# A change to a kernel

A Trainium2 kernel in Tile. Each change is traced through the code before it is run; then its result is given, and at the end why.

## The inputs

From the reference program:

~~~python
D_MODEL = 1024
BATCH = 1
SEQ = 256
DEPTH = 2
CHUNK = 64
N_META = 16
EPS = 1e-6
GLA_HEADS = 4
GLA_DV = D_MODEL // 2 // GLA_HEADS
GLA_DK = GLA_DV // 2
GLA_LOWRANK = 16
GLA_TAU = 16.0
FOX_DH = 64
FOX_HEADS = D_MODEL // 2 // FOX_DH
Q_BLOCK = 128
FORGET_BIAS_INIT = 4.0
D_FF = 128 * (-(-8 * D_MODEL // (3 * 128)))
CONV_W = 3
GLA_WIDTH = GLA_HEADS * GLA_DV
FOX_WIDTH = FOX_HEADS * FOX_DH
MIX_WIDTH = GLA_WIDTH + FOX_WIDTH
IN_SIZES = (GLA_HEADS * GLA_DK, GLA_HEADS * GLA_DK, GLA_WIDTH, GLA_WIDTH, GLA_LOWRANK,
            FOX_WIDTH, FOX_WIDTH, FOX_WIDTH, FOX_HEADS)
N_IN = sum(IN_SIZES)
DEPTH_2 = 1
ATTN_HEADS = 8
ATTN_KV_HEADS = 2
ATTN_HEAD_DIM = 64
Q_PER_KV = ATTN_HEADS // ATTN_KV_HEADS
WINDOW = 128
ATTN_BLOCK = WINDOW
ATTN_WIDTH = ATTN_HEADS * ATTN_HEAD_DIM
KV_WIDTH = ATTN_KV_HEADS * ATTN_HEAD_DIM
HGRN_HEADS = 4
HGRN_KEY_DIM = 128
HGRN_VAL_DIM = 128
HGRN_WIDTH = HGRN_HEADS * HGRN_VAL_DIM
HGRN_KEY_WIDTH = HGRN_HEADS * HGRN_KEY_DIM
def setup_inputs(seed=0):
    out = dict(first_inputs(seed))
    for name, value in second_inputs(seed + 1).items():
        if name != "x":
            out[name + "_2"] = value
    return out
def setup_inputs(seed=0):
    import zlib
    import numpy as np
    out = dict(_drawn_inputs(seed))
    spreads = {}
    factors = {'gla_norm': 2.797,
     'ln1_pre_2': 4.45,
     'ln1_post_2': 8.0,
     'ln2_post_2': 36.013,
     'attn_sinks_2': 21.648,
     'attn_out_norm_2': 5.398,
     'hgrn_lb_2': 8.0,
     'hgrn_out_norm_2': 8.0,
     'b_router_group_2': 3.673,
     'b_router_expert_2': 6.757}
    for name, (base, spread) in spreads.items():
        noise = np.random.default_rng([zlib.crc32(name.encode()), seed]).standard_normal(out[name].shape)
        drawn = base * np.exp(spread * noise) if base else spread * noise
        out[name] = __import__('jax').numpy.asarray(drawn.astype(out[name].dtype))
    for name, factor in factors.items():
        out[name] = (out[name] * factor).astype(out[name].dtype)
    return out
~~~

## The kernel

This version passes the check below. Parts that the changes do not touch are left out, as marked.

~~~python
from contextlib import ExitStack
import concourse.bass as bass
import concourse.tile as tile
from concourse import mybir
from concourse._compat import with_exitstack
F32 = mybir.dt.float32
F32R = mybir.dt.float32r
BF = mybir.dt.bfloat16
I32 = mybir.dt.int32
U32 = mybir.dt.uint32
AF = mybir.ActivationFunctionType
OP = mybir.AluOpType
AX = mybir.AxisListType
PSUM = bass.MemoryType.PSUM
NEG = -1e30
NT = 272
NM = 16
EPS = 1e-6
@with_exitstack
def kernel_body(ctx: ExitStack, tc: tile.TileContext, a: dict, out: bass.AP, dump=None):
    nc = tc.nc
    ctx.enter_context(tc.manual_schedule())
    pe, act, dve, pool, sp = nc.tensor, nc.scalar, nc.vector, nc.gpsimd, nc.sync
    def sb_pool(name, side="left", scope=ctx, **kw):
        return scope.enter_context(tc.tile_pool(name=name, bufs=1, side=side, **kw))
    const = sb_pool("const")
    state = sb_pool("state")
    small = sb_pool("small")
    ring = sb_pool("ring")
    ps_scope = ctx.enter_context(ExitStack())
    ps = ps_scope.enter_context(tc.tile_pool(name="ps", bufs=1, space=PSUM))
# ... lines 32 to 35 left out
    const1 = sb_pool("const1", "right", slots_scope)
    slots = sb_pool("slots", "right", slots_scope)
    def bank(tag, bufs, shape=(128, 512), dtype=F32):
        return ps.tile(list(shape), dtype, name=tag, tag=tag, bufs=bufs)
    def mm_bank(shape=(128, NT)):
        return bank("mm", 2, shape)
    def at_bank(shape=(128, 512)):
        return bank("at", 2, shape)
    def lg_bank(shape=(128, 512)):
        return bank("lg", 2, shape)
    def slot(tag, bufs, dtype=F32, n=NT, name=None):
        return slots.tile([128, n], dtype, name=name or tag, tag=tag, bufs=bufs)
    def sm(shape, name, bufs=2, dtype=F32):
        return small.tile(list(shape), dtype, name=name, tag=name, bufs=bufs)
    RING = 5
    def raw_tile(pl=ring, bufs=RING):
        return pl.tile([128, 2048], F32, name="raw", tag="raw", bufs=bufs)
    jp = const.tile([128, 128], F32)
    pool.iota(jp, pattern=[[1, 128]], base=0, channel_multiplier=-1, allow_small_or_imprecise_dtypes=True)
    xmeta = raw_tile()[:16, :1024]
    xtok = raw_tile().rearrange("p (i d) -> p i d", i=2)
    sp.dma_start(xmeta, a["meta_tokens"])
    for i in range(2):
        sp.dma_start(xtok[:, i], a["x"][0, i * 128:(i + 1) * 128, :])
    where = {}
    groups = [["attn_norm", "b_alpha"], ["ffn_norm", "gla_norm", "fox_norm", "final_norm", "c_2", "b_ada_2"],
              ["ln1_pre_2", "ln1_post_2", "ln2_pre_2", "ln2_post_2", "attn_out_norm_2", "hgrn_lb_2",
               "hgrn_out_norm_2"]]
    vrow, vcol, nrow = [], [], []
    for g, names in enumerate(groups):
        r = slots.tile([128, NT], F32, name="vrow", tag="tmp", bufs=8)
        n = 0
        for name in names:
            v = a[name].rearrange("(k p) -> k p", p=128) if len(a[name].shape) == 1 else \
                a[name].rearrange("l (k p) -> (l k) p", p=128)
            m = v.shape[0]
            (pool if g else act).dma_start(r[n:n + m, :128], v)
            where[name] = (g, n, m)
            n += m
        vrow.append(r), nrow.append(n)
        vcol.append(const.tile([128, n], F32, name="vcol%d" % g))
    w_au = const1.tile([16, 2, 256], F32)
    act.dma_start(w_au, a["w_alpha_up"].rearrange("l r c -> r l c"))
    bfor = const.tile([128, 2], F32)
    dve.memset(bfor, 0.0)
    for g in (32, 64, 96):
        act.dma_start(bfor[g:g + 8, :], a["b_forget"].rearrange("l h -> h l"))
    W = {"q": [], "next": 0, "tiles": {}, "from": {}}
    def wsm_load(l, eng):
        wsm = slots.tile([128, 8, 128], F32, name="wsm", tag="wsm", bufs=1)
        (pool if l else dve).memset(wsm, 0.0)
        wl = a["w_in"][l].rearrange("(k p) m -> p k m", p=128)
        eng.dma_start(wsm[:, :, 0:16], wl[:, :, 1536:1552])
        eng.dma_start(wsm[:, :, 32:40], wl[:, :, 3088:3096])
        W["tiles"][l, "sm"] = wsm
    def wsm_copy(l):
        wsm = W["tiles"][l, "sm"]
        for g in (64, 96):
            dve.tensor_copy(wsm[:, :, g:g + 8], wsm[:, :, 32:40])
    wsm_load(0, sp)
    ident = const.tile([128, 128], F32)
    dve.tensor_scalar(ident, jp, 0.0, None, op0=OP.is_equal)
    invd = const.tile([128, 1], F32)
    dve.memset(invd, 1.0 / 1024)
    nhalf = const.tile([128, 16], F32)
    dve.memset(nhalf, -0.5)
    def to_cols(g):
        pt = at_bank((128, 128))
        n = nrow[g]
        pe.transpose(pt[:, 0:n], vrow[g][:n, :128], ident[:n, :n])
        act.activation(vcol[g], pt[:, :n], AF.Copy)
    def cols(name):
        g, r0, n = where[name]
        return vcol[g][:, r0:r0 + n]
    def col(name, i):
        return cols(name)[:, i:i + 1]
    def stream_add(key, shape, ap):
        W["q"].append((key, shape, ap))
    def stream_load(pl):
        if W["next"] == len(W["q"]):
            return
        key, shape, ap = W["q"][W["next"]]
        if callable(ap):
            ap = ap()
        t = raw_tile(*pl)
        n = 1
        for s in shape:
            n *= s
        v = t[:, :n]
        if len(shape) == 2:
            v = v.rearrange("p (k m) -> p k m", k=shape[0])
        sp.dma_start(v, ap)
        W["tiles"][key] = v
        W["from"][key] = pl
        W["next"] += 1
    def stream_done(key):
        del W["tiles"][key]
        stream_load(W["from"].pop(key))
    def add_cols(key, w, c0, n=256):
        stream_add(key, (w.shape[0] // 128, n), w[:, c0:c0 + n].rearrange("(k p) m -> p k m", p=128))
    P = {"seq": [], "next": 0, "out": {}, "half": [], "used": 0, "pool": 4, "cap": 1 << 30}
    LA, SPLITS = 3, 4
    def piece_add(key, half):
        P["seq"].append((key, half))
    def piece_high(limit):
        while P["next"] < min(len(P["seq"]), limit, P["cap"]):
            i = P["next"]
            key, half = P["seq"][i]
            if key[1] == "q":
                m = key[2]
                srcs = [(slice(64 * j, 64 * j + 64), W["tiles"][2, "i", j][:, :, m * 64:(m + 1) * 64])
                        for j in range(2)]
                kk = 8
            elif key[1] == "o":
                kk, v = 8, W["tiles"][key]
                v = v[:, 4 - 4 * half:8 - 4 * half] if key[0] < 2 else v[:, half]
                srcs = [(slice(0, 128), v.rearrange("p a (b c) -> p (a b) c", c=128) if key[0] < 2 else
                         v.rearrange("p (a b) -> p a b", a=8))]
            else:
                v = W["tiles"][key]
                kk = v.shape[1]
                srcs = [(slice(0, 128), v[:, :, half * 128:(half + 1) * 128])]
            wh = split.tile([128, 8, 128], F32R, name="wh", tag="wh", bufs=SPLITS)[:, :kk]
            for sl, src in srcs:
                act.activation(wh[:, :, sl], src, AF.Copy)
            P["half"].append((i, key, half, kk, srcs, wh))
            P["next"] += 1
    def piece_low():
        for i, key, half, kk, srcs, wh in P["half"]:
            wl = split.tile([128, 8, 128], F32R, name="wl", tag="wl", bufs=SPLITS)[:, :kk]
            eng = pool if i % P["pool"] == P["pool"] - 1 else dve
            for sl, src in srcs:
                eng.tensor_tensor(wl[:, :, sl], src, wh[:, :, sl].bitcast(F32), op=OP.subtract)
            P["out"][i] = (wh, wl)
            if key[1] == "q":
                if key[2] == 3:
                    stream_done((2, "i", 0)), stream_done((2, "i", 1))
            elif half == 1 and key[1] != "sm":
                stream_done(key)
        P["half"].clear()
    def piece_take(ahead=LA):
        i = P["used"]
        P["used"] += 1
        piece_high(i + ahead if ahead < LA else i + 1 + LA)
        piece_low()
        return P["out"].pop(i)
    def piece_mm(po, piece, x, ks, tsl, first, last, off=0):
        wh, wl = piece
        n = len(ks)
        for j, k in enumerate(ks):
            xh, xl = x[k]
            f, e = first and j == 0, last and j == n - 1
            pe.matmul(po, wh[:, k - off], xh[:, tsl], start=f, stop=False)
            pe.matmul(po, wh[:, k - off], xl[:, tsl], start=False, stop=False)
            pe.matmul(po, wl[:, k - off], xh[:, tsl], start=False, stop=e)
    IN_TILES = [("fv0", 2576), ("fv1", 2832), ("fq0", 1552), ("fk0", 2064), ("fq1", 1808), ("fk1", 2320),
                ("gk", 256), ("gv0", 512), ("gv1", 768), ("gq", 0), ("gr0", 1024), ("gr1", 1280)]
    w_ada = a["w_ada_2"][0]
    def add_ada(g, k):
        stream_add(("ada", g, k), (2048,), w_ada[k * 128:(k + 1) * 128, g * 2048:(g + 1) * 2048])
    for l in range(2):
        piece_add((l, "sm"), 0)
        for n, c0 in IN_TILES:
            add_cols((l, n), a["w_in"][l], c0)
            piece_add((l, n), 0), piece_add((l, n), 1)
        for j in range(4):
            add_cols((l, "o", j), a["w_out"][l], j * 256)
        for j, half in ((0, 0), (1, 0), (0, 1), (1, 1), (2, 0), (2, 1), (3, 0), (3, 1)):
            piece_add((l, "o", j), half)
        for j in range(11):
            if j < 8:
# ... lines 207 to 209 left out
            for t in "ug":
                piece_add((l, t, j), 0), piece_add((l, t, j), 1)
        for j in range(4):
            for g, (k0, kn) in enumerate(((0, 8), (8, 8), (16, 6))):
                if l == 1 and j * 3 + g < 8:
                    add_ada(2, j * 3 + g)
                add_cols((l, "d", j, g), a["w_down"][l][k0 * 128:(k0 + kn) * 128], j * 256)
                piece_add((l, "d", j, g), 0), piece_add((l, "d", j, g), 1)
    w_in2, w_out2 = a["w_in_2"][0], a["w_out_2"][0]
    for j in (5, 6, 2, 0, 1, 3, 4, 7, 8, 9, 10):
        add_cols((2, "i", j), w_in2, j * 256)
        if j == 1:
            for m in range(4):
                piece_add((2, "q", m), 0)
        elif j != 0:
            piece_add((2, "i", j), 0), piece_add((2, "i", j), 1)
    for j in range(4):
        stream_add((2, "o", j), (2, 1024), w_out2[j * 256:(j + 1) * 256].rearrange("(k p) m -> p k m", p=128))
        piece_add((2, "o", j), 0), piece_add((2, "o", j), 1)
    FIXED, WIDE = 8, 12
    GROUPS = [(x, x + 1) for x in range(0, WIDE, 2)] + [tuple(range(x, x + 4)) for x in range(WIDE, 32, 4)]
    def expert_src(n, x):
        w = a["w_exp_%s_2" % n][0]
        if x < FIXED:
            return w[x].rearrange("(k p) m -> p k m", p=128)
        def src():
            e = nc.values_load(W["order"][0:1, x - FIXED:x - FIXED + 1], engines=[mybir.EngineType.SP], min_val=FIXED,
                               max_val=31)
            return w.rearrange("e (k p) m -> e p k m", p=128)[bass.ds(e, 1)].rearrange("e p k m -> (e p) k m")
        return src
    for group in GROUPS:
        for n in ("gate", "up", "down"):
            for x in group:
                stream_add((3, n, x), (8, 256) if n != "down" else (2, 1024), expert_src(n, x))
    R1 = (ring, RING)
    for _ in range(RING - 2):
        stream_load(R1)
    hT = state.tile([128, 8, NT], F32)
    def xslot(tag):
        return xp.tile([128, NT], F32R, name=tag, tag=tag, bufs=8)
    def split_x(src, g, n=NT):
        xh, xl = xslot("xh"), xslot("xl")
        act.activation(xh[:, :n], src, AF.Copy, scale=g)
        dve.scalar_tensor_tensor(xl[:, :n], src, g, xh[:, :n].bitcast(F32), op0=OP.mult, op1=OP.subtract)
        return xh, xl
    def sq_acc(acc, src, first):
        if first:
            act.activation(acc, src, AF.Square)
        else:
            sq = slot("tmp", 8)[:, :acc.shape[1]]
            act.activation(sq, src, AF.Square)
            dve.tensor_tensor(acc, acc, sq, op=OP.add)
    def rms_cols(acc, n):
        offs = [0, 128, n - 128] if n > 256 else [0, 128]
        m = len(offs)
        pm = at_bank((128, m))
        for i, o in enumerate(offs):
            pe.matmul(pm[:, i:i + 1], acc[:, o:o + 128], invd, start=True, stop=True)
        xx, r3 = sm((128, 3), "xx"), sm((128, 3), "r3")
        dve.tensor_scalar(xx[:, :m], pm, EPS, None, op0=OP.add)
        pool.tensor_tensor(r3[:, :m], xx[:, :m], nhalf[:, :m], op=OP.pow)
        return r3, offs
    def spread(r3, offs, n):
        pr = at_bank((128, n))
        for i, o in enumerate(offs):
            pe.transpose(pr[:, o:o + 128], r3[:, i:i + 1].to_broadcast([128, 128]), ident)
        rbc = sm((128, NT), "rbc")
        act.activation(rbc[:, :n], pr, AF.Copy)
        return rbc
    to_cols(0)
    acc = slot("acc", 2)
    xs = []
    def split_low(k):
        xh, xl, sq = xs[k]
        dve.scalar_tensor_tensor(xl, hT[:, k], col("attn_norm", k), xh.bitcast(F32), op0=OP.mult, op1=OP.subtract)
        if k:
            pool.tensor_tensor(acc, acc, sq, op=OP.add)
        xs[k] = (xh, xl)
    psm = at_bank((128, NT))
    ALL = slice(0, NT)
    for k in range(8):
        pt = bank(("mm", "lg")[k % 2], 2, (128, NT))
        pe.transpose(pt[:, 0:16], xmeta[:, k * 128:(k + 1) * 128], ident[:16, :16])
        for i in range(2):
            pe.transpose(pt[:, 16 + i * 128:144 + i * 128], xtok[:, i, k * 128:(k + 1) * 128], ident)
        xh, xl = xslot("xh"), xslot("xl")
        if k % 2:
            act.activation(hT[:, k], pt, AF.Copy)
        else:
            dve.tensor_copy(hT[:, k], pt)
        act.activation(xh, hT[:, k], AF.Copy, scale=col("attn_norm", k))
        sq = slot("tmp", 8) if k else acc
        act.activation(sq, hT[:, k], AF.Square)
        xs.append((xh, xl, sq))
        if k:
            split_low(k - 1)
        if k == 3:
            wsm_copy(0)
            first = piece_take(1)
        if k >= 4:
            piece_mm(psm, first, xs, (k - 4,), ALL, k == 4, False)
    split_low(7)
    piece_high(2)
    piece_low()
    piece_mm(psm, first, xs, range(4, 8), ALL, False, True)
    for _ in range(2):
        stream_load(R1)
    identb = const.tile([128, 128], BF)
    cmask = const1.tile([128, 128], BF)
    eqs = const1.tile([128, 4, 8], F32)
    nsel = const1.tile([128, 8, 128], BF)
    ones = const1.tile([128, NT], BF)
    reset = const1.tile([128, NT], BF)
    cb = const1.tile([128, NT], BF)
    ccol = const1.tile([128, 4, 88], F32)
    ccolf = ccol.rearrange("p a b -> p (a b)")
    hgla = const.tile([128, 8], F32)
    def conv_col(l, j, c):
        o = (l * 3 + j) * 44 + c
        return ccolf[:, o:o + 1]
    def conv_bias(l, c):
        o = 264 + l * 44 + c
        return ccolf[:, o:o + 1]
    modT = const.tile([128, 48], F32)
    gains = const.tile([128, 4, 8], F32)
    shp = const.tile([128, 8, 2, 2], F32R)
    lt = const.tile([128, 5, 4], F32)
    sink = const.tile([128, 2, 8], F32)
    hgain = const.tile([128, 4], F32)
    crep = const1.tile([128, 8, 32], F32)
    ada_ps = {}
    def late_setup():
        to_cols(1), to_cols(2)
        crow = slots.tile([88, 4, 128], F32, name="crow", tag="osq", bufs=1)
# ... lines 344 to 365 left out
        pt = at_bank((128, 4, 88))
# ... lines 367 to 389 left out
    def ada_step(g, k):
        if k == 0:
            ada_ps[g] = bank("o0", 1)
        w = W["tiles"][("ada", g, k)]
        for b in range(4):
            pe.matmul(ada_ps[g][32 * b:32 * b + 32, :], crep[:, k], w[:, b * 512:(b + 1) * 512],
                      start=k == 0, stop=k == 7, skip_group_check=True)
        stream_done(("ada", g, k))
        if k == 7:
            ada_ps[g, "m"] = slots.tile([128, 512], F32, name="mods", tag="osq", bufs=1)
            act.activation(ada_ps[g, "m"], ada_ps[g], AF.Copy)
    def ada_end(g):
        m = ada_ps[g, "m"]
        pt = at_bank((128, 4, 128))
        for s_ in range(4):
            pe.transpose(pt[:, s_], m[:, s_ * 128:(s_ + 1) * 128], ident)
        dve.tensor_tensor(modT[:, g * 16:(g + 1) * 16].rearrange("p (b s) -> p s b", b=4), pt[:, :, 0:128:32],
                          cols("b_ada_2")[:, g * 16:(g + 1) * 16].rearrange("p (b s) -> p s b", b=4), op=OP.add)
    def mod(i):
        return modT[:, i * 8:(i + 1) * 8]
    live = []
    later = {}
    now = [0]
    def at(d, fn, *args, first=False):
        q = later.setdefault(now[0] + d, [])
        q.insert(0 if first else len(q), (fn, args))
    def tick(fill=True):
        now[0] += 1
        if fill:
            piece_high(P["used"] + 1 + LA)
        for fn, args in later.pop(now[0], []):
            fn(*args)
        if fill:
            piece_low()
    def flush():
        while later:
            tick(False)
    def pump(n=1):
        for _ in range(n):
            for g in list(live):
                try:
                    next(g)
                except StopIteration:
                    live.remove(g)
    def token_major(tag, chunks):
        vt = slots.tile([128, 2, 512], F32, name=tag, tag=tag, bufs=1)
        vm = slots.tile([16, 512], F32, name=tag + "m", tag=tag + "m", bufs=1)
        for i in range(2):
            p = at_bank((128, 4, 128))
            for c in range(4):
                pe.transpose(p[:, c], chunks[c][:, 16 + i * 128:144 + i * 128], ident)
            pf = p.rearrange("p a b -> p (a b)")
            if i == 0:
                act.activation(vt[:, i], pf, AF.Copy)
            else:
                dve.tensor_copy(vt[:, i], pf)
        p = at_bank((16, 4, 128))
        for c in range(4):
            pe.transpose(p[:, c], chunks[c][:, 0:16], ident)
        act.activation(vm, p.rearrange("p a b -> p (a b)"), AF.Copy)
        return vt, vm
    live.append(late_setup())
    for l in range(2):
        T0 = 0 if l == 0 else 14
        qkv = {}
        mix = [None] * 8
        def fox_v():
            qkv["fvt"] = token_major("fvt", qkv["fv"])
            yield
        def fox():
            fvt, fvm = qkv["fvt"]
            o_t = [bank("o%d" % i, 1, (128, 8, 64)) for i in range(2)]
            den = [sm((128, 8), "den%d" % i, 1) for i in range(3)]
            obs = [None] * 3
            st = {}
            def logits(j, i):
                nk = 144 + 128 * i
                t0 = 16 + 128 * i
                for p in range(2):
                    h = 2 * j + p
                    lg = lg_bank((128, nk))
                    r = slice(64 * p, 64 * p + 64)
                    pe.matmul(lg, nsel[:, h, :], cb[:, 0:nk], start=True, stop=False)
                    pe.matmul(lg[:, t0:t0 + 128], identb, cmask, start=False, stop=False)
                    pe.matmul(lg, qkv["fq"][j][r, t0:t0 + 128], qkv["fk"][j][r, 0:nk], start=False, stop=True)
                    mx = sm((128, 1), "mx", 4)
                    dve.tensor_reduce(mx, lg, axis=AX.X, op=OP.max, negate=True)
                    e = slot("tmp", 8, name="e")
                    act.activation(e[:, :nk], lg, AF.Exp, bias=mx, accum_out=den[i][:, h:h + 1])
                    st[h, i] = e
            def turn(j, i):
                for p in range(2):
# ... lines 482 to 488 left out
                    pT = slots.tile([128, 384], F32, name="pT", tag="pT", bufs=3)
# ... lines 490 to 492 left out
            def pv(j, i):
                for p in range(2):
                    h = 2 * j + p
                    pT = st.pop((h, i))
                    hs = slice(h * 64, h * 64 + 64)
                    pe.matmul(o_t[i][:, h], pT[:16, 0:128], fvm[:, hs], start=True, stop=False)
                    for b in range(i + 1):
                        pe.matmul(o_t[i][:, h], pT[:, 128 + b * 128:256 + b * 128], fvt[:, b, hs],
                                  start=False, stop=b == i)
            def norm(i):
                n = 16 if i == 2 else 128
                o = o_t[i]
                sq = slots.tile([128, 512], F32, name="osq", tag="osq", bufs=1)
# ... lines 506 to 515 left out
            def norm2(i, n, o, f):
                obs[i] = slots.tile([128, 8, 64], F32, name="ob", tag="ob", bufs=3)
                dve.tensor_tensor(obs[i][:n], o, f[:n, 3, :, None].to_broadcast([n, 8, 64]), op=OP.mult)
# ... lines 519 to 537 left out
            def meta2(e):
                pt = at_bank((16, 8, 16))
                for h in range(8):
                    pe.transpose(pt[:, h], e[:, h], ident[:16, :16])
                pm = sm((16, 8, 16), "pm", 1)
                act.activation(pm, pt, AF.Copy)
                return pm
            def meta3(pm):
                o_t[2] = lg_bank((16, 8, 64))
                for h in range(8):
                    pe.matmul(o_t[2][:, h], pm[:, h], fvm[:, h * 64:h * 64 + 64], start=True, stop=True)
            todo = [(j, i) for j in range(4) for i in (0, 1)]
            nf = {}
            def meta():
                em = meta1()
                yield
                yield
                pm = meta2(em)
                yield
                meta3(pm)
                nf[2] = norm(2)
                yield
                yield
                yield
                norm2(2, *nf[2])
# ... lines 563 to 594 left out
        def gla_k():
# ... lines 596 to 612 left out
            kdm = slots.tile([16, 256], F32, name="kdm", tag="osqm", bufs=1)
# ... lines 614 to 625 left out
        def gla_s():
# ... lines 627 to 631 left out
            S = [slot("big", 44, name="S")[:, :256].rearrange("p (a b) -> p a b", a=2) for c in range(5)]
# ... lines 633 to 651 left out
        def gla_o():
# ... lines 653 to 656 left out
            for par in range(2):
# ... lines 658 to 667 left out
                sq = slots.tile([128, 512], F32, name="osq", tag="osq", bufs=1)
                sqm = slots.tile([16, 256], F32, name="osqm", tag="osqm", bufs=1)
                act.activation(sq, po.rearrange("p a b c -> p (a b c)"), AF.Square)
                act.activation(sqm, pm.rearrange("p a b -> p (a b)"), AF.Square)
                ob = slots.tile([128, 4, 128], F32, name="gob", tag="gob", bufs=2)
                obm = slots.tile([16, 2, 128], F32, name="gobm", tag="obm", bufs=2)
# ... lines 674 to 676 left out
                pool.memset(f[:, 0], 1.0)
                dve.tensor_reduce(f[:, 0, 0:4], sq.rearrange("p (a b) -> p a b", a=4), axis=AX.X, op=OP.add)
                dve.tensor_reduce(f[:16, 0, 4:6], sqm.rearrange("p (a b) -> p a b", a=2), axis=AX.X, op=OP.add)
                dve.tensor_scalar(f[:, 0], f[:, 0], 1.0 / 128, EPS, op0=OP.mult, op1=OP.add)
                pool.tensor_tensor(f[:, 1], f[:, 0], nhalf[:, :6], op=OP.pow)
# ... lines 682 to 684 left out
                dve.tensor_tensor(obm, obm, f[:16, 1, 4:6, None].to_broadcast([16, 2, 128]), op=OP.mult)
                obs.append((ob, obm))
            qkv["gob"] = obs
            yield
        def gla_out(c):
            ob, obm = qkv["gob"][c % 2]
            pt = at_bank((128, NT))
            pe.transpose(pt[:, 0:16], obm[:, c // 2], ident[:16, :16])
            for i in range(2):
                pe.transpose(pt[:, 16 + i * 128:144 + i * 128], ob[:, i * 2 + c // 2], ident)
            t = slot("tmp", 8)
            dve.scalar_tensor_tensor(t, pt, hgla[:, l * 4 + c:l * 4 + c + 1], qkv["gr"][c], op0=OP.mult, op1=OP.mult)
            mh, ml = slot("big", 44, F32R), slot("big", 44, F32R)
            act.activation(mh, t, AF.Copy)
            at(1, lambda: dve.tensor_tensor(ml, t, mh.bitcast(F32), op=OP.subtract))
            mix[c] = (mh, ml)
        if l:
            psm = at_bank((128, NT))
            piece_mm(psm, piece_take(), xs, range(8), ALL, True, True)
        r3, offs = rms_cols(acc, NT)
        pj = {}
        zz = slots.tile([128, 3, NT], F32, name="zz", tag="gvt", bufs=1)
        ez = slots.tile([128, 3, NT], F32, name="ez", tag="fvt", bufs=1)
        def log_gates():
            gates = slot("big", 44, name="gates")
            dve.tensor_tensor(gates, psm, pj["rbc"], op=OP.mult)
            yield
            act.activation(zz[:, 2], gates, AF.Identity, bias=bfor[:, l:l + 1])
            for p in range(2):
                pz = at_bank((128, NT))
                pe.matmul(pz, w_au[:, l, p * 128:(p + 1) * 128], gates[:16], start=True, stop=True)
                act.activation(zz[:, p], pz, AF.Identity, bias=col("b_alpha", l * 2 + p))
            act.activation(ez, zz, AF.Abs)
            yield
            act.activation(ez, ez, AF.Exp, scale=-1.0)
            yield
            act.activation(ez, ez, AF.Ln, bias=1.0)
            yield
            dve.scalar_tensor_tensor(zz, zz, 0.0, ez, op0=OP.min, op1=OP.subtract)
            yield
            cs = slot("big", 44, name="cs")
            dve.tensor_tensor_scan(cs, ones, zz[:, 2], 0.0, op0=OP.mult, op1=OP.add)
            Bc = [slot("big", 44, name="Bc") for _ in range(2)]
            for p in range(2):
                dve.tensor_tensor_scan(Bc[p], reset, zz[:, p], 0.0, op0=OP.mult, op1=OP.add)
            qkv["B"] = Bc
            yield
            p1 = slot("tmp", 8, BF, name="p1")
            dve.tensor_copy(p1, cs)
            dve.tensor_copy(cb[32:40], p1[32:40])
            dve.tensor_tensor(cs, cs, p1, op=OP.subtract)
            yield
            p2 = slot("tmp", 8, BF, name="p2")
            dve.tensor_copy(p2, cs)
            dve.tensor_copy(cb[64:72], p2[64:72])
            dve.tensor_tensor(cs, cs, p2, op=OP.subtract)
            dve.tensor_copy(cb[96:104], cs[96:104])
            yield
        def gr_out(t):
            th = slot("tmp", 8, name="th")
            act.activation(th, t, AF.Tanh, scale=0.5)
            at(1, gr_out2, t, th)
        def gr_out2(t, th):
            dve.scalar_tensor_tensor(t, th, 1.0, t, op0=OP.add, op1=OP.mult)
            qkv["grn"] = qkv.get("grn", 0) + 1
        def gla_outs():
            for c in range(4):
                while "gob" not in qkv or qkv.get("grn", 0) <= c:
                    yield
                gla_out(c)
                yield
        def in_out(n, po, t):
            if n[1] == "q":
                dve.scalar_tensor_tensor(t, po, 0.125, pj["rbc"], op0=OP.mult, op1=OP.mult)
            else:
                dve.tensor_tensor(t, po, pj["rbc"], op=OP.mult)
            if n[:2] == "gr":
                gr_out(t)
        u = 0
        for n, _ in IN_TILES:
            for half in range(2):
                tick()
                po = mm_bank() if u else lg_bank((128, NT))
                piece = piece_take()
                piece_mm(po, piece, xs, range(4), ALL, True, False)
                if u >= 9:
                    pump()
                piece_mm(po, piece, xs, range(4, 8), ALL, False, True)
                if u == 0:
                    pj["rbc"] = spread(r3, offs, NT)
                    live.append(log_gates())
                t = slot("big", 44, name="pj")
                at(1, in_out, n, po, t, first=True)
                qkv.setdefault(n[:2], []).append(t)
                pump()
                for m, g in (("fv1", fox_v), ("fk0", fox), ("gk", gla_k), ("gv1", gla_s), ("gq", gla_o)):
                    if (n, half) == (m, 1):
                        at(2, lambda g=g: live.append(g()))
                u += 1
        live.append(gla_outs())
        NN = NT - T0
        TT = slice(T0, NT)
        acc = slot("acc", 2)
        xn = [None] * 8
        def out_1(m, po):
            dve.tensor_tensor(hT[:, m, T0:], hT[:, m, T0:], po, op=OP.add)
            xh, xl = xslot("xh"), xslot("xl")
            g = col("ffn_norm", l * 8 + m)
            act.activation(xh[:, :NN], hT[:, m, T0:], AF.Copy, scale=g)
            sq = acc if m == 0 else slot("tmp", 8)
            act.activation(sq[:, :NN], hT[:, m, T0:], AF.Square)
            xn[m] = xh, xl
            at(1, out_2, m, xh, xl, g, sq)
        def out_2(m, xh, xl, g, sq):
            dve.scalar_tensor_tensor(xl[:, :NN], hT[:, m, T0:], g, xh[:, :NN].bitcast(F32), op0=OP.mult,
                                     op1=OP.subtract)
            if m:
                dve.tensor_tensor(acc[:, :NN], acc[:, :NN], sq[:, :NN], op=OP.add)
# ... lines 803 to 819 left out
        xs = xn
        D0 = 0 if l == 0 else 2
        NO = NN - D0
# ... lines 823 to 825 left out
        def conv_1(po, c, st):
            if c < 22 and c % 2 == 0:
                n = "fvt" if (c // 2) % 2 else "gvt"
                st["cv"] = slots.tile([128, 4, NT], F32, name="cv", tag=n, bufs=1)
            hs = slot("tmp", 8, name="hs")
            dve.tensor_tensor(hs[:, :NN], po, fl["rbc"][:, :NN], op=OP.mult)
            t = st["cv"][:, (c // 22) * 2 + c % 2, :NO]
            act.activation(t, hs[:, D0:NN], AF.Identity, bias=conv_bias(l, c), scale=conv_col(l, 2, c))
            st[c] = t
            at(1, conv_2, hs, t, c, st)
        def conv_2(hs, t, c, st):
            for j in (1, 0):
                s = 2 - j
                if D0:
                    o, i = t, hs[:, D0 - s:NN - s]
                else:
                    o, i = t[:, s:], hs[:, 0:NO - s]
                dve.scalar_tensor_tensor(o, i, conv_col(l, j, c), o, op0=OP.mult, op1=OP.add)
            if c >= 22:
                at(1, conv_3, t, c, st)
        def conv_3(t, c, st):
            act.activation(t, t, AF.Silu)
            at(1, conv_4, t, c, st)
        def conv_4(g, c, st):
            u = st.pop(c - 22)
            dve.tensor_tensor(u, u, g, op=OP.mult)
            mh, ml = slot("big", 44, F32R), slot("big", 44, F32R)
            act.activation(mh[:, :NO], u, AF.Copy)
            hid.append((mh, ml))
            at(1, lambda: dve.tensor_tensor(ml[:, :NO], u, mh[:, :NO].bitcast(F32), op=OP.subtract))
# ... lines 856 to 878 left out
        acc, acc2 = slot("acc", 2), None
        xs = []
# ... lines 881 to 889 left out
        def down_1(m, po):
# ... lines 891 to 905 left out
            at(1, down_2, m, xh, xl, g, n, src, sq)
        def down_2(m, xh, xl, g, n, src, sq):
            dve.scalar_tensor_tensor(xl[:, :n], src, g, xh[:, :n].bitcast(F32), op0=OP.mult, op1=OP.subtract)
            if m:
                for s_, ac in zip(sq, (acc, acc2)):
                    dve.tensor_tensor(ac[:, :NO], ac[:, :NO], s_[:, :NO], op=OP.add)
# ... lines 912 to 934 left out
    for n, ac in enumerate((acc, acc2)):
# ... lines 936 to 945 left out
    for _ in range(N2):
# ... lines 947 to 951 left out
    def c1(tag, bufs, shape=(256,), dtype=F32, pl=t2):
        return pl.tile([128] + list(shape), dtype, name=tag, tag=tag, bufs=bufs)
    def q4(name):
        return t2.tile([128, 4, 256], F32, name=name, tag="q4", bufs=6)
    xv = hT[:, :, 16:].rearrange("p k (i d) -> p i k d", i=2)
    wrg = keep.tile([128, 8, 64], F32, name="wrg")
    lrow = keep.tile([128, 64], F32, name="lrow")
    it = keep.tile([128, 2, 64], F32, name="it")
    before = keep.tile([128, 128], BF, name="before")
    onesb = keep.tile([128, 128], BF, name="onesb")
# ... lines 962 to 968 left out
    def w2k(name):
        return c1("w2k", 4, (512,), F32, t2l)
# ... lines 971 to 1006 left out
        dve.tensor_scalar(before, jp, 0.0, None, op0=OP.is_gt)
# ... lines 1008 to 1025 left out
        pt = at_bank((128, 64))
        for k in range(8):
            pe.matmul(pt, mod(3)[:, k:k + 1].to_broadcast([128, 128]), wr[:, k], start=k == 0, stop=k == 7)
        dve.tensor_tensor(lrow, pt, br, op=OP.add)
        dve.tensor_tensor(wrg, wr, gains[:, 2, :, None].to_broadcast([128, 8, 64]), op=OP.mult)
        yield
    H = {}
    def gates():
        F = H["F"]
        B, LF, EB, EMB = [q4(n) for n in ("hb", "lf", "eb", "emb")]
# ... lines 1036 to 1085 left out
    def head(h):
        ih = H.pop(("ih", h))
        pt = at_bank((128, 2, 128))
# ... lines 1089 to 1100 left out
        S = q4("S").rearrange("p a b -> p (a b)")[:, :896].rearrange("p (c b) -> p c b", c=7)
# ... lines 1102 to 1155 left out
        po = [bank("o%d" % i, 1, (128, 8, 64)) for i in range(2)]
# ... lines 1157 to 1190 left out
        def pv(i, j):
            pT = st.pop((i, j))
            for g in range(2):
                for b in range(i + 1):
                    pe.matmul(po[i][:, 4 * g + j], pT[:, g, b], sv[:, b, 64 * g:64 * g + 64], start=b == 0, stop=b == i)
# ... lines 1196 to 1230 left out
    def swa_out(c):
        pt = at_bank((128, 256))
        for i in range(2):
            pe.transpose(pt[:, i * 128:(i + 1) * 128], H["on"][i][:, c * 128:(c + 1) * 128], ident)
        if c < 1:
            mh, ml = [c1("mx", 2, (256,), F32R, t2l) for _ in range(2)]
        else:
            mh, ml = xslot("xh"), xslot("xl")
        g = col("attn_out_norm_2", c)
        act.activation(mh[:, A2], pt, AF.Copy, scale=g)
        dve.scalar_tensor_tensor(ml[:, A2], pt, g, mh[:, A2].bitcast(F32), op0=OP.mult, op1=OP.subtract)
        mix2[c] = (mh, ml)
    rb = {}
    def silu2(th, t, dst, kind, h):
        dve.scalar_tensor_tensor(dst, th[:, A2], 1.0, t[:, A2], op0=OP.add, op1=OP.mult)
        if kind == "h":
            dve.scalar_tensor_tensor(dst, dst, 0.5, H["EB"][:, h], op0=OP.mult, op1=OP.mult)
        H[kind, h, "done"] = 1
    def proj_out(kind, h, po):
# ... lines 1250 to 1255 left out
        if kind == "f":
            if "F" not in H:
                H["F"] = q4("f")
            F = H["F"][:, h]
# ... lines 1260 to 1286 left out
    def values(vT):
        pt = at_bank((128, 2, 128))
        for i in range(2):
            pe.transpose(pt[:, i], vT[:, i * 128:(i + 1) * 128], ident)
        H["sv"] = c1("sv", 1, (2, 128))
        act.activation(H["sv"], pt, AF.Copy)
# ... lines 1293 to 1299 left out
        po = (lg_bank if u < 2 else mm_bank)((128, 258))
# ... lines 1301 to 1308 left out
        at(1, proj_out, kind, h, po, first=u != 1)
# ... lines 1310 to 1315 left out
    def out_mm(k, i, piece):
        wh, wl = [w.rearrange("p (d a) b -> p d (a b)", d=2) for w in piece]
        mh, ml = mix2[k]
        ti = slice(i * 128, (i + 1) * 128)
        for x, w in ((mh, wh), (mh, wl), (ml, wh)):
            for d in range(2):
                pe.matmul(pm[i][d], x[:, ti], w[:, d], start=k == 0 and x is mh and w is wh,
                          stop=k == 7 and x is ml, skip_group_check=True)
# ... lines 1324 to 1344 left out
    for _ in range(N2B):
        stream_load((ring2b, N2B))
    ss = sm((128, 2, 8), "ss", 1)
    x3T = sb_pool("t2e", "right", t2l_scope).tile([128, 8, 256], F32, name="x3T")
    pl = [bank("o%d" % i, 1, (128, 64)) for i in range(2)]
    lgt = keep.tile([128, 2, 64], F32, name="lgt")
    tt = {}
    def post_1(i):
        for d in range(2):
            tt[i, d] = w2k("tt")
        for d in range(2):
            e = d if i else 1 - d
            sq = c1("sq", 2, (512,), F32, t2l)
            act.activation(sq, pm[i][d], AF.Square, accum_out=ss[:, i, d:d + 1])
            dve.tensor_tensor(tt[i, e], pm[i][e], arow[:, 4 * e:4 * e + 4].rearrange("p a b -> p (a b)"), op=OP.mult)
        dve.tensor_tensor(ss[:, i, 2:3], ss[:, i, 0:1], ss[:, i, 1:2], op=OP.add)
        dve.tensor_scalar(ss[:, i, 2:3], ss[:, i, 2:3], 1.0 / 1024, EPS, op0=OP.mult, op1=OP.add)
        pool.tensor_tensor(ss[:, i, 3:4], ss[:, i, 2:3], nhalf[:, :1], op=OP.pow)
    def post_2(i):
        for d in range(2):
            xd = xv[:, i, 4 * d:4 * d + 4]
            dve.scalar_tensor_tensor(xd, tt[i, d].rearrange("p (a b) -> p a b", a=4), ss[:, i, 3:4], xd, op0=OP.mult,
                                     op1=OP.add)
    def post_2b(i):
        for d in range(2):
            xd = xv[:, i, 4 * d:4 * d + 4]
            pt = at_bank((128, 4, 128))
            for c in range(4):
                pe.transpose(pt[:, c], xv[:, i, 4 * d + c], ident)
            act.activation(x3T[:, 4 * d:4 * d + 4, i * 128:(i + 1) * 128], pt, AF.Copy)
            sq = c1("sq", 2, (512,), F32, t2l)
            act.activation(sq.rearrange("p (a b) -> p a b", a=4), xd, AF.Square, accum_out=ss[:, i, 4 + d:5 + d])
    def post_3(i):
        dve.tensor_tensor(ss[:, i, 6:7], ss[:, i, 4:5], ss[:, i, 5:6], op=OP.add)
        dve.tensor_scalar(ss[:, i, 6:7], ss[:, i, 6:7], 1.0 / 1024, EPS, op0=OP.mult, op1=OP.add)
        pool.tensor_tensor(ss[:, i, 7:8], ss[:, i, 6:7], nhalf[:, :1], op=OP.pow)
        for k in range(8):
            for h in range(2):
                t = i * 128 + h * 64
                pe.matmul(pl[i][64 * h:64 * h + 64], x3T[:, k, t:t + 64], wrg[:, k], start=k == 0, stop=k == 7,
                          skip_group_check=True)
# ... lines 1386 to 1408 left out
    p3 = ctx.enter_context(tc.tile_pool(name="p3", bufs=1, space=PSUM))
    for _ in range(N3):
        stream_load((ring3, N3))
    def c3(tag, bufs, shape, dtype=F32):
        return t3.tile([128] + list(shape), dtype, name=tag, tag=tag, bufs=bufs)
    def b3(tag, bufs, shape=(512,)):
        return p3.tile([128] + list(shape), F32, name=tag, tag=tag, bufs=bufs)
# ... lines 1416 to 1422 left out
    def parts(i):
        h, z, f = [t[:, i].rearrange("p (a b) -> p a b", a=8) for t in (hh, hl, hf)]
        act.activation(h, xv[:, i], AF.Copy, scale=ss[:, i, 7:8])
        act.activation(f, xv[:, i], AF.Copy, scale=ss[:, i, 7:8])
        pool.tensor_tensor(z, f, h.bitcast(F32), op=OP.subtract)
# ... lines 1428 to 1447 left out
    PQ, XG, PT, WS, YG = {}, {}, {}, {}, {}
    BATCHES = [GROUPS[b:b + 2] for b in range(0, len(GROUPS), 2)]
    def xg_tile(b):
        return c3("xg%d" % (b % 2), 1, (8, 256))
    def onehots(b):
        n, m = sum(len(g) for g in BATCHES[b]), 128 // len(BATCHES[b][0])
        x0 = BATCHES[b][0][0]
        PQ[b] = c3("P", 2, (2, 256), F32R)
        ps_ = (pos if x0 < FIXED else posA)[:, :, x0:x0 + n]
        for i in range(2):
            dve.tensor_tensor(PQ[b][:, i, :n * m].rearrange("p (a b) -> p a b", a=n),
                              it[:, 1:2, 0:m].to_broadcast([128, n, m]), ps_[:, i, :, None].to_broadcast([128, n, m]),
                              op=OP.is_equal)
        XG[b] = xg_tile(b)
# ... lines 1462 to 1483 left out
        pt = b3("g", 1, (256 + 2 * n,))
# ... lines 1485 to 1499 left out
        for c0, n in ((0, "gate"), (256, "up")):
# ... lines 1501 to 1503 left out
                              W["tiles"][3, n, x][:, k], start=k == 0, stop=k == 7, skip_group_check=True)
# ... lines 1505 to 1512 left out
    def down_1(sg):
        pt = b3("dn", 2, (2, 128))
        for f in range(2):
            pe.transpose(pt[:, f], sg[:, f * 128:(f + 1) * 128], ident)
        hm = c3("hm", 1, (2, 128))
        dve.tensor_copy(hm, pt)
        return hm
# ... lines 1520 to 1527 left out
                    pe.matmul(pd[r], hm[:, f, r], W["tiles"][3, "down", x][:, f, d * 512:(d + 1) * 512], start=f == 0,
                              stop=f == 1, skip_group_check=True)
# ... lines 1530 to 1535 left out
    LAST = len(GROUPS) - 1
    def scatter(p):
        parts = YG.pop(p)
        for i in range(2):
            for n, part in enumerate(parts):
                for d in range(2):
                    pe.matmul(y[i][d], PT[p][:, i * 128:(i + 1) * 128], part[:, d * 512:(d + 1) * 512],
                              start=False, stop=p == LAST and n == 1, skip_group_check=True)
        del PT[p]
# ... lines 1545 to 1567 left out
    NV = 32 - FIXED
# ... lines 1569 to 1581 left out
    def over_both(o, hot, v):
        for j in range(2):
            dve.tensor_tensor(t4[:, j], hot[:, j], v[:, j, :, None].to_broadcast([128, 2, 32]), op=OP.mult)
        dve.tensor_tensor(o, t4[:, 0], t4[:, 1], op=OP.add)
    def two_parts(c, w):
        dve.tensor_copy(w2[:, :, c, 0], w[:, :, c])
        dve.tensor_tensor(w2[:, :, c, 1], w[:, :, c], w2[:, :, c, 0].bitcast(F32), op=OP.subtract)
# ... lines 1589 to 1593 left out
    cmp = [t3.tile([128, NV, NV], F32, name="cmp", tag=t, bufs=1) for t in ("yl", "yh")]
# ... lines 1595 to 1625 left out
    def most_over(mx):
        pt = b3("g", 1, (128,))
        pe.transpose(pt[0:1, :], mx, ident)
        dve.tensor_reduce(over[0:1], pt[0:1, :], axis=AX.X, op=OP.max)
    def dense():
        h2T = t3.tile([128, 8, 256], F32, name="h2T", tag="xg0", bufs=1)
        for k in range(8):
            z = t3.tile([128, 2, 128], F32, name="z", tag="sg", bufs=1)
# ... lines 1634 to 1645 left out
        with tc.For_i(0, 32, 1) as e:
# ... lines 1647 to 1649 left out
            for n, c0 in (("gate", 0), ("up", 256)):
                for f in range(2):
                    w = t3.tile([128, 4, 256], F32, name="wfb", tag=("yh", "yl")[f], bufs=1)
# ... lines 1653 to 1659 left out
            wd = [t3.tile([128, 1024], F32, name="wd%d" % f, tag=("yh", "yl")[f], bufs=1) for f in range(2)]
# ... lines 1661 to 1676 left out
    DENSE = 6
    for p in range(len(GROUPS)):
# ... lines 1679 to 1691 left out
        if p == LAST - 1:
            gbrow = t3.tile([128, 8, 128], F32, name="gbrow", tag="xg0", bufs=1)
# ... lines 1694 to 1709 left out
    fin = t3.tile([128, 4, 512], F32, name="fin", tag="xg1", bufs=1)
    for i in range(2):
        for d in range(2):
            act.activation(fin[:, d], y[i][d], AF.Square, accum_out=ss[:, i, d:d + 1])
            tt[i, d] = t3.tile([128, 512], F32, name="of", tag="P", bufs=2) if i == 0 else fin[:, 2 + d]
# ... lines 1715 to 1724 left out
_INS = ["x", "meta_tokens", "attn_norm", "w_in", "w_alpha_up", "b_alpha", "b_forget", "gla_norm", "fox_norm", "w_out",
# ... lines 1726 to 1729 left out
def kernel(**inputs):
# ... lines 1731 to 1735 left out
    for name in _INS:
        v = np.ascontiguousarray(inputs[name])
        arrays[f"in_{name}_dram"] = v
        aps[name] = nc.dram_tensor(f"in_{name}_dram", v.shape, mybir.dt.from_np(v.dtype), kind="ExternalInput").ap()
    out = nc.dram_tensor("out_0_dram", (1, 256, 1024), F32, kind="ExternalOutput").ap()
# ... lines 1741 to 1745 left out
~~~

## The check

Each version is built for the chip and then run in the instruction-level simulator with its race detector on. The run must end, and the outputs must be finite and agree with the reference within bounds. A version can fail by a data race, a semaphore race, a deadlock, NaN or inf, wrong values, a read of memory that it has not written, or a refusal by the build. The simulator fills memory that was never written with NaN and refuses most reads of bytes that still belong to an earlier tile. Tile gives a tile its slot at its first write; tiles of one tag take their slots in the order in which the code first writes them, while other ready work may be reordered; a deadlock over slots is found when the kernel is built. The race detector takes semaphore waits and drains, with what follows from them, as order. Queue order serves between TensorE's matmuls and transposes, except in the row-tile case below; on another engine it does not order a compute instruction's write after an earlier compute instruction's read, whatever the distance. It also counts as data races, when nothing orders them, two engines on one PSUM bank and 32-partition quadrant, reads included; two matmuls from different row tiles of one tiling mode into one bank and quadrant; and two Pool instructions in which different Q7 cores both read or both write the same 16 partitions, the cores being counted from each operand's start partition. A wait on an engine's compute instruction covers its earlier compute instructions. Most reads of SBUF or PSUM bytes last written under another tensor's name are refused, padding included.

## Change 1, to the kernel above

~~~diff
--- before.py
+++ after.py
@@ -54,9 +54,9 @@
     pool.iota(jp, pattern=[[1, 128]], base=0, channel_multiplier=-1, allow_small_or_imprecise_dtypes=True)
     xmeta = raw_tile()[:16, :1024]
     xtok = raw_tile().rearrange("p (i d) -> p i d", i=2)
-    sp.dma_start(xmeta, a["meta_tokens"])
     for i in range(2):
         sp.dma_start(xtok[:, i], a["x"][0, i * 128:(i + 1) * 128, :])
+    sp.dma_start(xmeta, a["meta_tokens"])
     where = {}
     groups = [["attn_norm", "b_alpha"], ["ffn_norm", "gla_norm", "fox_norm", "final_norm", "c_2", "b_ada_2"],
               ["ln1_pre_2", "ln1_post_2", "ln2_pre_2", "ln2_post_2", "attn_out_norm_2", "hgrn_lb_2",
@@ -80,6 +80,8 @@
     dve.memset(bfor, 0.0)
     for g in (32, 64, 96):
         act.dma_start(bfor[g:g + 8, :], a["b_forget"].rearrange("l h -> h l"))
+    ready = const.tile([128, 1], F32)
+    act.activation(ready, bfor[:, 0:1], AF.Copy)
     W = {"q": [], "next": 0, "tiles": {}, "from": {}}
     def wsm_load(l, eng):
         wsm = slots.tile([128, 8, 128], F32, name="wsm", tag="wsm", bufs=1)
@@ -92,7 +94,6 @@
         wsm = W["tiles"][l, "sm"]
         for g in (64, 96):
             dve.tensor_copy(wsm[:, :, g:g + 8], wsm[:, :, 32:40])
-    wsm_load(0, sp)
     ident = const.tile([128, 128], F32)
     dve.tensor_scalar(ident, jp, 0.0, None, op0=OP.is_equal)
     invd = const.tile([128, 1], F32)
@@ -124,7 +125,11 @@
         v = t[:, :n]
         if len(shape) == 2:
             v = v.rearrange("p (k m) -> p k m", k=shape[0])
-        sp.dma_start(v, ap)
+        if W["next"]:
+            sp.dma_start(v, ap)
+        else:
+            for h in (slice(0, 128), slice(128, 256)):
+                sp.dma_start(v[:, :, h], ap[:, :, h])
         W["tiles"][key] = v
         W["from"][key] = pl
         W["next"] += 1
@@ -194,10 +199,15 @@
     def add_ada(g, k):
         stream_add(("ada", g, k), (2048,), w_ada[k * 128:(k + 1) * 128, g * 2048:(g + 1) * 2048])
     for l in range(2):
-        piece_add((l, "sm"), 0)
-        for n, c0 in IN_TILES:
+        if l:
+            piece_add((l, "sm"), 0)
+        for i, (n, c0) in enumerate(IN_TILES):
             add_cols((l, n), a["w_in"][l], c0)
             piece_add((l, n), 0), piece_add((l, n), 1)
+            if l == 0 and i == 0:
+                add_after = len(P["seq"])
+        if l == 0:
+            P["seq"].insert(add_after + 1, ((l, "sm"), 0))
         for j in range(4):
             add_cols((l, "o", j), a["w_out"][l], j * 256)
         for j, half in ((0, 0), (1, 0), (0, 1), (1, 1), (2, 0), (2, 1), (3, 0), (3, 1)):
@@ -242,8 +252,11 @@
             for x in group:
                 stream_add((3, n, x), (8, 256) if n != "down" else (2, 1024), expert_src(n, x))
     R1 = (ring, RING)
-    for _ in range(RING - 2):
+    for i in range(RING - 2):
         stream_load(R1)
+        if i == 0:
+            wsm_load(0, sp)
+            wsm_copy(0)
     hT = state.tile([128, 8, NT], F32)
     def xslot(tag):
         return xp.tile([128, NT], F32R, name=tag, tag=tag, bufs=8)
@@ -278,42 +291,40 @@
         return rbc
     to_cols(0)
     acc = slot("acc", 2)
+    ALL = slice(0, NT)
     xs = []
     def split_low(k):
-        xh, xl, sq = xs[k]
+        xh, xl = xs[k]
         dve.scalar_tensor_tensor(xl, hT[:, k], col("attn_norm", k), xh.bitcast(F32), op0=OP.mult, op1=OP.subtract)
-        if k:
-            pool.tensor_tensor(acc, acc, sq, op=OP.add)
-        xs[k] = (xh, xl)
-    psm = at_bank((128, NT))
-    ALL = slice(0, NT)
     for k in range(8):
-        pt = bank(("mm", "lg")[k % 2], 2, (128, NT))
-        pe.transpose(pt[:, 0:16], xmeta[:, k * 128:(k + 1) * 128], ident[:16, :16])
+        pt = bank(("mm", "lg", "at")[k % 3], 2, (128, NT))
         for i in range(2):
             pe.transpose(pt[:, 16 + i * 128:144 + i * 128], xtok[:, i, k * 128:(k + 1) * 128], ident)
+        pe.transpose(pt[:, 0:16], xmeta[:, k * 128:(k + 1) * 128], ident[:16, :16])
         xh, xl = xslot("xh"), xslot("xl")
         if k % 2:
             act.activation(hT[:, k], pt, AF.Copy)
         else:
             dve.tensor_copy(hT[:, k], pt)
         act.activation(xh, hT[:, k], AF.Copy, scale=col("attn_norm", k))
-        sq = slot("tmp", 8) if k else acc
-        act.activation(sq, hT[:, k], AF.Square)
-        xs.append((xh, xl, sq))
+        xs.append((xh, xl))
         if k:
             split_low(k - 1)
         if k == 3:
-            wsm_copy(0)
-            first = piece_take(1)
-        if k >= 4:
-            piece_mm(psm, first, xs, (k - 4,), ALL, k == 4, False)
+            piece_high(1)
+        if k == 5:
+            piece_low()
     split_low(7)
     piece_high(2)
     piece_low()
-    piece_mm(psm, first, xs, range(4, 8), ALL, False, True)
     for _ in range(2):
         stream_load(R1)
+    for g in range(2):
+        sq = slots.tile([128, 4, NT], F32, name="sq", tag=("fvt", "gvt")[g], bufs=1)
+        act.activation(sq, hT[:, 4 * g:4 * g + 4], AF.Square)
+        ac = slot("tmp", 8) if g else acc
+        dve.tensor_reduce(ac, sq.rearrange("p k t -> p t k"), axis=AX.X, op=OP.add)
+    dve.tensor_tensor(acc, acc, ac, op=OP.add)
     identb = const.tile([128, 128], BF)
     cmask = const1.tile([128, 128], BF)
     eqs = const1.tile([128, 4, 8], F32)
@@ -454,6 +465,8 @@
         qkv = {}
         mix = [None] * 8
         def fox_v():
+            while "B" not in qkv:
+                yield
             qkv["fvt"] = token_major("fvt", qkv["fv"])
             yield
         def fox():
@@ -467,6 +480,7 @@
                 t0 = 16 + 128 * i
                 for p in range(2):
                     h = 2 * j + p
+                    assert "cb" in qkv
                     lg = lg_bank((128, nk))
                     r = slice(64 * p, 64 * p + 64)
                     pe.matmul(lg, nsel[:, h, :], cb[:, 0:nk], start=True, stop=False)
@@ -698,11 +712,13 @@
             act.activation(mh, t, AF.Copy)
             at(1, lambda: dve.tensor_tensor(ml, t, mh.bitcast(F32), op=OP.subtract))
             mix[c] = (mh, ml)
+        pj = {}
+        def narrow():
+            ps_ = at_bank((128, NT))
+            piece_mm(ps_, piece_take(), xs, range(8), ALL, True, True)
+            return (ps_,) + rms_cols(acc, NT)
         if l:
-            psm = at_bank((128, NT))
-            piece_mm(psm, piece_take(), xs, range(8), ALL, True, True)
-        r3, offs = rms_cols(acc, NT)
-        pj = {}
+            psm, r3, offs = narrow()
         zz = slots.tile([128, 3, NT], F32, name="zz", tag="gvt", bufs=1)
         ez = slots.tile([128, 3, NT], F32, name="ez", tag="fvt", bufs=1)
         def log_gates():
@@ -739,6 +755,7 @@
             dve.tensor_copy(cb[64:72], p2[64:72])
             dve.tensor_tensor(cs, cs, p2, op=OP.subtract)
             dve.tensor_copy(cb[96:104], cs[96:104])
+            qkv["cb"] = 1
             yield
         def gr_out(t):
             th = slot("tmp", 8, name="th")
@@ -770,11 +787,13 @@
                 if u >= 9:
                     pump()
                 piece_mm(po, piece, xs, range(4, 8), ALL, False, True)
-                if u == 0:
+                if u == (0 if l else 2):
+                    if l == 0:
+                        psm, r3, offs = narrow()
                     pj["rbc"] = spread(r3, offs, NT)
                     live.append(log_gates())
                 t = slot("big", 44, name="pj")
-                at(1, in_out, n, po, t, first=True)
+                at(1 if l else max(1, 3 - u), in_out, n, po, t, first=l or u > 2)
                 qkv.setdefault(n[:2], []).append(t)
                 pump()
                 for m, g in (("fv1", fox_v), ("fk0", fox), ("gk", gla_k), ("gv1", gla_s), ("gq", gla_o)):
~~~

### Trace

1. The hunks in diff order.
 - The `xmeta` DMA moves behind the two `xtok` DMAs (ring tag `raw`).
 - New const tile `ready` [128,1], written by ACT from `bfor[:, 0:1]`.
 - `wsm_load(0, sp)` moves behind the first `stream_load`, with `wsm_copy(0)` right after it (tag `wsm`).
 - The first streamed tile (0,"fv0") arrives as two column halves.
 - The l=0 piece order: (0,"sm") is inserted at `add_after + 1`.
 - Entry loop: `pt` cycles over tags mm, lg, at; the xmeta transpose comes last; the per-k squares, the Pool adds and the early `psm` matmuls go; `piece_high(1)` at k=3, `piece_low()` at k=5.
 - `acc` is built from two [128,4,272] `sq` tiles in tags fvt and gvt.
 - `fox_v` waits for `"B"`; `logits` asserts `"cb"`; `log_gates` sets it.
 - `narrow()` makes psm, r3 and offs: for l=1 up front, for l=0 at u=2. The first two `in_out` calls of l=0 are deferred.

2. Loads. Does anything read `xmeta` too early? It is still written by its own DMA under its own name, and the transposes follow in the code, so Tile orders them. The ring slots may be handed out in the other order, which nothing indexes. `ready` reads a `bfor` that `dve.memset(bfor, 0.0)` filled whole and the act DMAs partly overwrote; nothing reads `ready`. An SBUF-to-SBUF ACT copy is legal, and the growth is a few bytes per partition.

3. `wsm`. DVE memset, two SP DMAs into columns 0:16 and 32:40, then DVE copies of 32:40 to 64:72 and 96:104. Could DVE and SP wait in a circle? The memset precedes the DMAs, and those wait for nothing later; the DVE copy waits only for the DMAs. No cycle. The first reader is the sm `piece_high`, in the tick of u=0, after all of them.

4. Split load. `W["next"]` is 0 only for the first key; shape (8,256) gives `v` [128,8,256], and slices 0:128 and 128:256 cover it all. `ap` is not callable here. The halves are also exactly what pieces 0 and 1 read.

5. Piece order. After i=0 the sequence holds 2 entries, so `add_after` is 2 and sm goes to index 3: fv0h0, fv0h1, fv1h0, sm, fv1h1, fq0h0, fq0h1. Takes: u=0 gets 0, u=1 gets 1, u=2 gets 2, and `narrow()` at u=2 gets 3, which is sm. u=3 gets 4, fv1h1. The indices match the weights. From index 4 on, numbering equals the old one.

6. `wh`/`wl` slots, SPLITS=4. The entry loop makes 0, and `piece_high(2)` and `piece_low()` after it make 1. Tick u=0 calls `piece_high(0+1+3)`: 2, 3; four live. Tick u=1: limit 5, index 4 takes 0's slot, whose matmuls were issued at u=0. Tick u=2: limit 6, index 5 takes 1's slot. Inside `narrow`: i=3, limit 7, index 6 takes 2's slot; both halves of u=2's `piece_mm` already stand before it. Tick u=3: limit 8, index 7 takes 3's slot, read in `narrow`. No wait points forward.

7. Ring. `piece_low` after the loop now processes fv0 half 1, so `stream_done` runs there and loads one tile, followed by two `stream_load(R1)`. Is five exceeded? xmeta, xtok and three streams were five; fv0, xmeta and xtok are finished by then, and three new ones come in: five. All readers of the freed slots (PE transposes, the ACT copy, the DVE subtraction) are issued earlier.

8. Entry loop. Banks by k: mm, lg, at, mm, lg, at, mm, lg; each is evacuated in its own trip by DVE or ACT. The reversed transposes write disjoint columns 16:272, then 0:16. A PE transpose overwrites what it writes and nothing accumulates here, so bits cleared by the later one cost nothing. Are these different row tiles of one mode? One uses 128 rows, the other starts at row 0 with 16, so they are not two separate row tiles of one mode; queue order serves. `split_low(k-1)` unpacks pairs and `xs` already holds pairs, as `piece_mm` expects.

9. `acc`. For g=0, ACT squares hT[:,0:4] into [128,4,272]; the reduce over `p t k` gives [128,272] into `acc`, its first write. For g=1 the result goes to a tmp slot, still named `ac` when `acc + ac` is formed. Each sum covers four chunks, eight in all. The size of 1088 floats equals `cv`, which already uses those tags. All operands are in SBUF on ACT and DVE.

10. Tags fvt and gvt. Order in fvt: sq, ez, fvt. ez first appears in log_gates after sq was reduced. Could `fox_v` claim the slot while ez is still needed? log_gates starts in u=2's pump: u2 gates, u3 zz/abs, u4 Exp, u5 Ln, u6 min/subtract, u7 scans and `"B"`. `fox_v` goes live at tick u=5 (`at(2)` from u=3), yields at u=5 and u=6, and at u=7 runs behind log_gates in `live`. ez's last read was u=6. The added wait closes exactly the case that the two-unit delay would have opened.

11. `cb`. log_gates: u8 gives p1; u=9's mid pump gives p2, `cb[96:104]` and `qkv["cb"] = 1`. `fox` is queued at u=7 with `at(2)`, live at tick u=9, and its first step is in that same mid pump, after log_gates in the list. `qkv["fvt"]` exists since u=7. The assert holds, with no slack; for l=1 the generator starts two units earlier.

12. `in_out`. u=0: at(3); u=1: at(2); u=2: at(1); all fall in tick u=3, and `pj["rbc"]` is set at u=2. PSUM: u=0 holds one lg bank, u=1 and u=2 both mm banks. u=3's `mm_bank()` comes after that tick has issued their DVE reads. No slot waits on a later instruction. The pj tiles are in tag `big`, 44 deep; `gates` is merely written first.

13. `at` banks at u=2: psm and pm, then pr from `spread`. psm stays live until `gates`, which needs rbc, which needs pr. Is pr stuck? pm is freed by the DVE add that reads it, issued inside `rms_cols`, so pr has that slot. The l=1 path forms the same sequence psm, pm, pr. In u=2's pump `late_setup` may run before log_gates with psm live; the printed parts take one at bank at a time (`to_cols`, `pt`), and one slot is free. late_setup is partly left out, so no more can be said.

14. Names. `narrow` reads `acc` and `xs` at call time; for l=0 that is u=2, before `acc = slot("acc", 2)` is rebound behind the loop. `psm` is rebound before log_gates' first `next`. `wsm` bytes are all written through the memset, so psm has no unwritten rows.

15. Weighing. Piece indices, slots, banks and generator timing all close. The riskiest new access is `fox_v`'s write into the slot that ez held, closed by `while "B" not in qkv`; next is the tight `cb` assert, closed by list order in `pump`. What remains is late_setup's unseen use of at banks at u=2. The forecast is that the version passes.

Verdict before the run: it passes the check (chance of passing: 88 in 100).

### Result

The version passed the check.

## Why change 1 passed

A near version deadlocked:

~~~text
DeadlockException: Deadlock detected!
Tile fvt_556 (needed by I-563, InstActivation from kernel.py::454) is waiting for a slot of tag 'fvt' (without tag= or offset=, a tile's tag is its name) of pool 'slots' (bufs=1); all of that tag's slots are held by ez_256.
Tile at_570 (needed by I-571, InstMatmult from kernel.py::459) is waiting for a slot of tag 'at' (without tag= or offset=, a tile's tag is its name) of pool 'ps' (bufs=2); all of that tag's slots are held by at_558, at_564.
[cut]
~~~

From that version to this one:

~~~diff
--- before.py
+++ after.py
@@ -466,4 +466,6 @@
         mix = [None] * 8
         def fox_v():
+            while "B" not in qkv:
+                yield
             qkv["fvt"] = token_major("fvt", qkv["fv"])
             yield
~~~

The change starts `log_gates` for l=0 at u=2 instead of u=0, while `fox_v` still goes live at u=5. `ez` and the `fvt` tile share tag `fvt` with bufs=1. `log_gates` issues Ln on `ez` at u=5 and its last read, `dve.scalar_tensor_tensor(zz, zz, 0.0, ez, ...)`, only at u=6. In the kernel before the change that read stood at u=4, ahead of `token_major` at u=5, so the start units of the two generators kept the order without a wait.

The near version lacks only `while "B" not in qkv: yield`. At u=5 `token_major` then stands before the u=6 read. The message shows `fvt_556`, needed by the ACT copy I-563, waiting for a slot held by `ez_256`, and the next transpose bank `at_570` waiting behind `at_558` and `at_564`. The cycle likely closes on DVE: `dve.tensor_copy(vt[:, i], pf)` is issued before the subtract that would release `ez`; the message is cut there.

With the wait, `"B"` is set at u=7, after that read, and `fox_v` follows `log_gates` in `live`, so its first write comes after the release. The slot rule comes from the message; the order comes from the code.

On a chip. No chip run of this version is shown, and a pass in the simulator leaves that open.

The trace in hindsight. Step 10 decided it, and its unit counts agree with the code: Ln at u=5, the subtract at u=6, `"B"` at u=7. The near run confirms the danger it named: `fvt_556` waits on `ez_256`. The pass also settles step 13's open doubt about `late_setup` and the `at` banks at u=2, which rested on left-out lines, and step 11's tight `cb` assert, which the build did not trip.

To carry over. When a generator is started later in a unit-by-unit schedule, recount for each bufs=1 tag it shares whether its last read is still issued before the next tile's first write, since a fixed delay elsewhere may have been the only protection.
